# A change to a kernel

A Trainium2 kernel in raw Bass. Each change is traced through the code before it is run; then its result is given, and at the end why.

## The inputs

From the reference program:

~~~python
D_MODEL = 1024
BATCH = 1
SEQ = 512
DEPTH = 1
D_POOL = D_MODEL // 2
POOL_WINDOWS = (2, 4, 8, 16)
POOL_GROUP = D_POOL // len(POOL_WINDOWS)
D_GLA_V = D_MODEL // 2
GLA_HEADS = 4
GLA_DK = (D_GLA_V // 2) // GLA_HEADS
GLA_DV = D_GLA_V // GLA_HEADS
GLA_RANK = 16
GATE_NORM = 16.0
GLA_CHUNK = 64
D_IN = D_POOL + 2 * GLA_HEADS * GLA_DK + 2 * D_GLA_V + 2 * GLA_RANK
N_EXPERTS = 32
N_GROUPS = 4
EXPERTS_PER_GROUP = N_EXPERTS // N_GROUPS
TOP_K = 2
D_FF = 512
MOE_BLOCK = 512
EPS = 1e-6
kernel_name = "hybrid_pool_gla_groupmoe_adaln_encoder"
_drawn_inputs = setup_inputs
def setup_inputs(seed: int = 0) -> dict:
    key = jax.random.key(seed)
    ks = jax.random.split(key, 20)
    f32 = jnp.float32
    nrm = lambda k, shape, scale: jax.random.normal(k, shape, f32) * scale
    L, D = DEPTH, D_MODEL
    return {
        "x": nrm(ks[0], (BATCH, SEQ, D), 1.0),
        "c": nrm(ks[1], (BATCH, D), 1.0),
        "w_mod": nrm(ks[2], (L, D, 6 * D), 0.5 * D ** -0.5),
        "b_mod": nrm(ks[3], (L, 6 * D), 0.02),
        "w_in": nrm(ks[4], (L, D, D_IN), D ** -0.5),
        "w_pool": nrm(ks[5], (L, len(POOL_WINDOWS), POOL_GROUP, POOL_GROUP), POOL_GROUP ** -0.5),
        "pool_scale": 1.0 + nrm(ks[6], (L, D_POOL), 0.02),
        "w_gk_up": nrm(ks[7], (L, 2, GLA_RANK, GLA_HEADS * GLA_DK), GLA_RANK ** -0.5),
        "b_gk": nrm(ks[8], (L, 2, GLA_HEADS * GLA_DK), 0.1),
        "gla_norm_g": 1.0 + nrm(ks[9], (L, GLA_DV), 0.02),
        "w_out": nrm(ks[10], (L, D, D), D ** -0.5),
        "w_router": nrm(ks[11], (D, N_EXPERTS), D ** -0.5),
        "b_router": nrm(ks[12], (N_EXPERTS,), 0.01),
        "w1": nrm(ks[13], (L, N_EXPERTS, D, D_FF), D ** -0.5),
        "w3": nrm(ks[14], (L, N_EXPERTS, D, D_FF), D ** -0.5),
        "w2": nrm(ks[15], (L, N_EXPERTS, D_FF, D), D_FF ** -0.5),
        "final_g": 1.0 + nrm(ks[16], (D,), 0.02),
    }
def setup_inputs(seed=0):
    import zlib
    import numpy as np
    out = dict(_drawn_inputs(seed))
    spreads = {}
    factors = {'pool_scale': 5.452, 'b_gk': 4.255, 'gla_norm_g': 4.331, 'final_g': 2.869}
    for name, (base, spread) in spreads.items():
        noise = np.random.default_rng([zlib.crc32(name.encode()), seed]).standard_normal(out[name].shape)
        drawn = base * np.exp(spread * noise) if base else spread * noise
        out[name] = __import__('jax').numpy.asarray(drawn.astype(out[name].dtype))
    for name, factor in factors.items():
        out[name] = (out[name] * factor).astype(out[name].dtype)
    return out
~~~

## The kernel

This version passes the check below. Parts that the changes do not touch are left out, as marked.

~~~python
from contextlib import ExitStack
import numpy as np
import concourse.bass as bass
from concourse import mybir
F32 = mybir.dt.float32
F32R = mybir.dt.float32r
BF16 = mybir.dt.bfloat16
I32 = mybir.dt.int32
ALU = mybir.AluOpType
ACT = mybir.ActivationFunctionType
AX_X = mybir.AxisListType.X
P = 128
D = 1024
S = 512
KD = D // P
NT = S // P
DG = 512
WINDOWS = (2, 4, 8, 16)
HEADS, DK, DV = 4, 64, 128
RANK = 16
CHUNK = 64
NCH = S // CHUNK
GATE_NORM = 16.0
E_N, G_N, EPG = 32, 4, 8
DFF = 512
KF = DFF // P
EPS = 1e-6
CAP = 64
PAIRS = E_N // 2
ROUNDS = S // CAP
UNIT = 4096
SLOTS = 8
PRE_SLOTS = 4
UPP = 6
PPI = 4
ITERS = PAIRS // PPI
EXTRA_STEPS = 11
HALVES_FIRST = (0, 2, 4, 6, 1, 3, 5, 7)
EXTRA_UP = 6
EXTRA_AHEAD = EXTRA_STEPS - EXTRA_UP + 1
A_AHEAD = Y_AHEAD = 2
SC = dict(c=(0, 8), bmod=(8, 24), pscale=(24, 28), bgk=(28, 32), ng=(32, 33), eps=(33, 34))
SC_N = 34
CP = dict(ident=(0, 128), iota=(128, 192), off=(192, 200))
CP_N = 200
CT = dict(reset=(0, 512), ones=(512, 640), sel=(640, 768), lower=(768, 896), fold=(896, 928))
CT_N = 928
CM_N = 256
CE_N = 2 * 26
def pool_offsets():
    out, at, ed = [], 0, 0
    for w in WINDOWS:
        out.append((at, w // 2, ed))
        at += S + w - 1
        ed += w - 1
    return out, at, ed
POOL_AT, POOL_N, EDGE_N = pool_offsets()
# ... lines 58 to 82 left out
JOBS = ([f"mr{i}" for i in range(4)] + ["mcol"] + [f"xT{k}" for k in range(KD)]
# ... lines 84 to 94 left out
JOB = {n: i for i, n in enumerate(JOBS)}
assert len(JOB) == len(JOBS)
STREAM = (["m0", "m1", "m2", "m3", "u", "qk", "v", "g"] + [f"m{i}" for i in range(4, 12)] + ["wo0", "wo1"])
SU = {n: i for i, n in enumerate(STREAM)}
PRE_UNITS = len(STREAM)
SPLIT = ["u", "qk", "v", "g", "wo0", "wo1"]
DEPTH = 4
POOL_T = 2
LAST_JOB = ["u3", "k1", "v3", "g3", "wo03", "wo13"]
OUT_SCALAR = ([f"mr{i}" for i in range(4)] + [f"xT{k}" for k in range(KD)]
# ... lines 105 to 110 left out
OUT_VECTOR = (["mcol"] + [f"v{i}" for i in range(4)] + [f"mb{i}" for i in range(4, 8)]
# ... lines 112 to 116 left out
PRE_USES = [len(range(i, PRE_UNITS, PRE_SLOTS)) if i < PRE_SLOTS else 0 for i in range(SLOTS)]
def build(nc, A, out, g2_row, x1_row):
    ctx = ExitStack()
    with ctx:
        def sb(name, shape, dt=F32):
            return ctx.enter_context(nc.sbuf_tensor(name, shape, dt))
        def sem(name):
            return ctx.enter_context(nc.semaphore(name))
        first = (nc.sbuf_base + 63) // 64 * 64
        total = SLOTS * UNIT + 4 * UNIT + 3 * D + 960
        def place(name, at, shape, dt=F32):
            n = 1
            for d_ in shape[1:]:
                n *= d_
            assert at + n <= total or dt == BF16
            return nc.alloc_sbuf_tensor_at(name, shape, dt, offset=first + 4 * at)
        assert first + 4 * total <= nc.sbuf_usable_end
        X1, BIG, MID, LOW = (SLOTS * UNIT + i * UNIT for i in range(4))
        YA = SLOTS * UNIT + 4 * UNIT
# ... lines 136 to 156 left out
        extra_rows = place("extra_rows", YA, [P, D])
# ... lines 158 to 160 left out
        after = place("after", 4 * UNIT, [P, 2 * UNIT])
# ... lines 162 to 166 left out
        def take(n):
            at[0] += n
            assert at[0] <= 960
            return keep[:, at[0] - n:at[0]]
# ... lines 171 to 179 left out
        w_slot = take(2)
# ... lines 181 to 238 left out
        xg = low[:, 512:2560].rearrange("p (b k s) -> p b k s", b=2, k=KD)
        sil = low[:, 2560:3072]
# ... lines 241 to 245 left out
        bank = [ctx.enter_context(nc.psum_tensor(f"bank{i}", [P, 512], F32)) for i in range(8)]
        def sems(names):
            return [sem(n) for n in names.split()]
        landed = [sem(f"landed{i}") for i in range(SLOTS)]
# ... lines 250 to 255 left out
        h_parts, wr_parts, w_hi_ready, w_lo_ready, chunk_used = sems("h_parts wr_parts w_hi_ready w_lo_ready chunk_used")
        cat_hi_ready, cat_lo_ready, h2_hi_ready, h2_lo_ready, x1_saved = sems(
            "cat_hi_ready cat_lo_ready h2_hi_ready h2_lo_ready x1_saved")
        pads_zero, pooled, neg_abs, gate_exp, softplus, b_ready = sems("pads_zero pooled neg_abs gate_exp softplus b_ready")
        exp_ready, qe_ready, kd_ready, att_zero = sems("exp_ready qe_ready kd_ready att_zero")
        ss_done, ss_root, rst_ready, cat_ready, scaled, h2_scaled, h2_first, h2_ready, lgt_done, lgt_out, chosen, routed = sems(
            "ss_done ss_root rst_ready cat_ready scaled h2_scaled h2_first h2_ready lgt_done lgt_out chosen routed")
        g2_saved, moe_init, first_weights, sum_zero = sems("g2_saved moe_init first_weights sum_zero")
        rank_cols, p_ready, gath, rows_ready, turned, xg_ready, pt_psum, pt_ready, w_ready = sems(
            "rank_cols onehot_ready gathered rows_ready turned xg_ready pt_psum pt_ready w_ready")
        a_done, sil_ready, hid_ready, t_done, hidt_ready = sems(
            "up_done sil_ready hid_ready hid_transposed hidt_ready")
        y_done, yh_ready, yl_ready, c_done, acc_done = sems("down_done yh_ready yl_ready combined acc_done")
        extra, extra_vector, extra_down, extra_hi, extra_lo, extra_c = sems(
            "extra_step extra_vector extra_down extra_hi extra_lo extra_combined")
        fin_add, end_pool, fin_table = sems("fin_add end_pool fin_table")
        end_ready, tail_in, fin_mul, fin_ssq, fin_std, fin_rec, fin, stored = sems(
            "end_ready tail_in fin_mul fin_ssq fin_std fin_rec fin stored")
        block = ctx.enter_context(nc.Block())
        w_mod, w_in, w_out = A["w_mod"][0], A["w_in"][0], A["w_out"][0]
        def rows(w):
            return w.rearrange("(k p) n -> p k n", p=P)
        def unit(slot, k):
            return ring[:, slot, :].rearrange("p (k n) -> p k n", k=k)
        def pre_source(n):
            name = STREAM[n]
            if name[0] == "m":
                i = int(name[1:])
                return rows(w_mod)[:, :, i * 512:(i + 1) * 512]
            if name[:2] == "wo":
                i = int(name[2:])
                return rows(w_out)[:, :, i * 512:(i + 1) * 512]
            i = dict(u=0, qk=1, v=2, g=3)[name]
            return rows(w_in)[:, :, i * 512:(i + 1) * 512]
# ... lines 290 to 296 left out
        def landed_at(n, it):
            slot = n % SLOTS
            return 16 * (PRE_USES[slot] + n // SLOTS + 1) + 16 * 3 * it
        def full(eng, name):
            eng.wait_ge(job_done, JOB[name] + 1)
            return bank[JOB[name] % 8]
        def read_out(eng, name):
            if name in OUT_SCALAR:
                eng.wait_ge(out_scalar, OUT_SCALAR.index(name) + 1)
            else:
                eng.wait_ge(out_vector, OUT_VECTOR.index(name) + 1)
        def further_rounds(eng, p, extra_round):
            most = eng.value_load(count_i[0:1, bass.ds(p, 1)], min_val=0, max_val=S)
            with eng.If(most > CAP):
                extra_round(1)
                with eng.If(most > 2 * CAP):
                    with eng.Fori(2, ROUNDS) as r:
                        with eng.If(most > r * CAP):
                            extra_round(r)
        def used_up(eng, n):
            name = STREAM[n]
            if name in SPLIT:
                count = KD * (SPLIT.index(name) + 1)
                eng.wait_ge(w_hi_ready, count)
                eng.wait_ge(w_lo_ready, count)
            else:
                eng.wait_ge(job_done, JOB["mr" + name[1:]] + 1)
        @block.sync
        def _(sp):
# ... lines 326 to 334 left out
            def expert_unit(n, it):
                slot = n % SLOTS
                pair, k = n // UPP, n % UPP
                e = 2 * (PPI * it + pair) + k % 2
                w, kk = ((w1_r, KD), (w3_r, KD), (w2_r, KF))[k // 2]
                src = w[:, bass.ds(e, 1), :, :].rearrange("p e k n -> p (e k) n")
                sp.dma_start(unit(slot, kk), src).then_inc(landed[slot], 16)
# ... lines 342 to 347 left out
                    sp.dma_start(x1_row.rearrange("(t p) n -> p t n", p=P), x1[:, :, :]).then_inc(x1_saved, 16)
                    sp.wait_ge(job_done, JOB["wo13"] + 1)
                elif n == 6:
                    sp.wait_ge(routed, 1)
                    sp.wait_ge(job_done, len(JOBS))
                    sp.wait_ge(out_vector, len(OUT_VECTOR))
                expert_unit(n, 0)
            per = UPP * PPI
            extra_n = sp.alloc_register("sp_extra_rounds")
            sp.reg_mov(extra_n, 0)
            def slot_used_up(n, it):
                pair, k = (n - SLOTS) // UPP, (n - SLOTS) % UPP
                p = PPI * it + pair
                if k == 0:
                    further_rounds(sp, p, lambda r: sp.reg_add(extra_n, extra_n, 1))
                    rounds = sp.snap(extra_n)
                    sp.wait_ge(a_done, 2 * p + (1 + A_AHEAD))
                    sp.wait_ge(extra, rounds * EXTRA_STEPS + 1)
                elif k < 4:
                    sp.wait_ge(a_done, 2 * p + (1 + k // 2 + A_AHEAD))
                else:
                    sp.wait_ge(y_done, 2 * p + (2 + Y_AHEAD))
            with sp.Fori(0, ITERS - 1) as it:
                for n in range(SLOTS, SLOTS + per):
                    slot_used_up(n, it)
                    expert_unit(n, it)
            for n in range(SLOTS, per):
# ... lines 375 to 386 left out
        def h2_tile(eng, t):
            if t < POOL_T:
                eng.wait_ge(h2_first, t + 1)
            else:
                eng.wait_ge(h2_ready, t + 1 - POOL_T)
        def partial_bank(t):
            return bank[JOB[f"hT{t // 2}{t % 2}"] % 8]
        @block.tensor
        def _(pe):
            mm = nc.tensor.matmul
            todo = iter(JOBS)
            def start(name):
                assert next(todo) == name, name
                j = JOB[name]
                if j >= 8:
                    read_out(pe, JOBS[j - 8])
                return bank[j % 8]
            def slot_in(name, k=KD):
                n = SU[name]
                pe.wait_ge(landed[n % PRE_SLOTS], 16 * (n // PRE_SLOTS + 1))
                return unit(n % PRE_SLOTS, k)
            def mod_rows(i):
                b = start(f"mr{i}")
                w = slot_in(f"m{i}")
                for k in range(KD):
                    j = k % 4
                    last = mm(b[32 * j:32 * j + 32, :], cb[:, k, :], w[:, k, :], start=k < 4, stop=k >= 4,
                              tile_position=(0, 32 * j), skip_group_check=True)
                last.then_inc(job_done, 1)
# ... lines 416 to 418 left out
            def mod_columns(i0, i1):
                read_out(pe, f"mr{i1 // 4 - 1}")
                for i in range(i0, i1):
                    last = mm(columns[:, i:i + 1], modr[:, i * P:(i + 1) * P], sel[:, 0:1], start=True, stop=True)
                return last
            def x_transposed(k):
                b = start(f"xT{k}")
                for t in range(NT):
                    last = nc.tensor.transpose(b[:, t * P:(t + 1) * P], xn[:, t, k * P:(k + 1) * P], ident)
                last.then_inc(job_done, 1)
# ... lines 429 to 441 left out
            def three(out_, hi, lo, w_h, w_l, k, stop, stationary_w):
                for n, (x_, y_) in enumerate(((hi, w_h), (hi, w_l), (lo, w_h))):
                    lhs, rhs = (y_, x_) if stationary_w else (x_, y_)
                    last = mm(out_, lhs, rhs, start=k == 0 and n == 0, stop=stop and n == 2)
                return last
            def low_rank():
                b = start("r")
                pe.wait_ge(wr_parts, 1)
                for k in range(KD):
                    last = three(b[:, :], h_hi[:, k, :], h_lo[:, k, :], wr_hi[:, k, :], wr_lo[:, k, :], k, k == KD - 1, True)
                last.then_inc(job_done, 1)
            def product(unit_name, names, a_hi, a_lo, stationary_w, ready=None):
                banks = []
                for k in range(KD):
# ... lines 456 to 491 left out
            def mod_pair(i):
                for j in (i, i + 1):
                    mod_rows(j)
                for j in (i, i + 1):
                    b = start(f"mb{j}")
                    read_out(pe, f"mr{j}")
                    mm(b[:, :], sel, mrow[:, j % 2, :], start=True, stop=True).then_inc(job_done, 1)
# ... lines 499 to 559 left out
            def sums_of_squares():
                read_out(pe, "mb11")
                for h in range(HEADS):
                    read_out(pe, f"o{h}")
                    last = mm(squares[32 * h:32 * h + 32, :], ones[:, 0:32], sq[:, h, :], start=True, stop=True,
                              tile_position=(0, 32 * h), skip_group_check=True)
                last.then_inc(ss_done, 1)
            def norms_spread():
                pe.wait_ge(rst_ready, 1)
                for h in range(HEADS):
                    b = norm_banks[h]
                    r_ = slice(32 * h, 32 * h + 32)
                    mm(b[:, :], sel[r_, :], rst[r_, :], start=True, stop=True, tile_position=(32 * h, 0)).then_inc(job_done, 1)
            def cat_parts(k):
                pe.wait_ge(cat_hi_ready, k + 1)
                pe.wait_ge(cat_lo_ready, k + 1)
            def cat_parts_and_norms(k):
                if k == 1:
                    sums_of_squares()
                elif k == 3:
                    norms_spread()
                cat_parts(k)
# ... lines 582 to 588 left out
            def router(t):
                read_out(pe, f"hT{t}1")
                for k in range(KD):
                    j = k % 4
                    last = mm(partial_bank(t)[32 * j:32 * j + 32, 0:P], wrt[:, k, :], h2t[:, k, t * P:(t + 1) * P],
                              start=k < 4, stop=k >= 4, tile_position=(0, 32 * j), skip_group_check=True)
                last.then_inc(lgt_done, 1)
            def logits(t):
                pe.wait_ge(lgt_out, t + 1)
                return mm(lg[:, t * E_N:(t + 1) * E_N], logits_t[:, t * P:(t + 1) * P], fold, start=True, stop=True)
# ... lines 599 to 628 left out
            SUM_BANKS = (TB, CA, Y0, Y1)
            EXTRA_BANKS = (TB, CA, A1, A3, G0, G1, Y0, Y1)
            extra_n = pe.alloc_register("pe_extra_rounds")
            pe.reg_mov(extra_n, 0)
            def gather(done=None):
                for hf, g in ((0, G0), (1, G1)):
                    c = slice(hf * 512, (hf + 1) * 512)
                    for t in range(NT):
                        mm(g[:, :], onehot_t[:, t, :], h2_hi[:, t, c], start=t == 0, stop=False)
                        last = mm(g[:, :], onehot_t[:, t, :], h2_lo[:, t, c], start=False, stop=t == NT - 1)
                    if done is not None:
                        last.then_inc(done, 1)
                return last
            def turn_rows(rows_, done=None):
                for k in range(KD):
                    g = (G0, G1)[k // 4]
                    last = nc.tensor.transpose(g[:, (k % 4) * P:(k % 4 + 1) * P], rows_[:, k * P:(k + 1) * P], ident)
                    if done is not None and k % 4 == 3:
                        last.then_inc(done, 1)
                return last
            def slots_to_partitions():
                for t in range(NT):
                    nc.tensor.transpose(CA[:, t * P:(t + 1) * P], onehot[:, t, :], ident)
                for e in range(2):
                    for t in range(NT):
                        last = mm(A1[e * CAP:(e + 1) * CAP, 0:1], onehot[:, t, e * CAP:(e + 1) * CAP],
                                  gw_pair[:, t, e:e + 1], start=t == 0, stop=t == NT - 1)
                return last
            def up_product(n0, xb, w):
                bk = (A1, A3)[w]
                for k in range(KD):
                    for e in range(2):
                        n = n0 + 2 * w + e
                        last = mm(bk[e * CAP:(e + 1) * CAP, :], xb[:, k, e * CAP:(e + 1) * CAP],
                                  unit(n % SLOTS, KD)[:, k, :], start=k == 0, stop=k == KD - 1)
                return last
            def down_half(n0, hf):
                bk = (Y0, Y1)[hf]
                for k in range(KF):
                    for e in range(2):
                        n = n0 + 4 + e
                        last = mm(bk[e * CAP:(e + 1) * CAP, :], hid_t[:, k, e * CAP:(e + 1) * CAP],
                                  unit(n % SLOTS, KF)[:, k, hf * 512:(hf + 1) * 512],
                                  start=k == 0, stop=k == KF - 1)
                return last
            def combine_group(g, pt, bk):
                t, hf = g // 2, g % 2
                c = slice(hf * 512, (hf + 1) * 512)
                mm(bk[:, :], slot_tok[:, pt, t * P:(t + 1) * P], y_hi[:, c], start=True, stop=False)
                return mm(bk[:, :], slot_tok[:, pt, t * P:(t + 1) * P], y_lo[:, c], start=False, stop=True)
            def combine(p, pt, groups):
                for g in groups:
                    if g == 0:
                        pe.wait_ge(yh_ready, 2 * p + 2)
                        pe.wait_ge(yl_ready, 2 * p + 2)
                        pe.wait_ge(pt_ready, p + 2)
                        pe.wait_ge(hidt_ready, p + 1)
                    elif g >= 4:
                        pe.wait_ge(acc_done, 8 * p + (g - 3))
                    combine_group(g, pt, SUM_BANKS[g % 4]).then_inc(c_done, 1)
            def next_gather(q, first=False):
                pe.wait_ge(p_ready, q + 1)
                if not first:
                    pe.wait_ge(xg_ready, 2 * q)
                gather(gath)
                if not first:
                    pe.wait_ge(acc_done, 8 * q)
                    pe.wait_ge(sil_ready, q)
                else:
                    pe.wait_ge(first_weights, 1)
                    pe.wait_ge(routed, 1)
                slots_to_partitions().then_inc(pt_psum, 1)
            def next_turn(q):
                pe.wait_ge(rows_ready, 2 * q + 2)
                turn_rows(xg_rows, turned)
# ... lines 704 to 707 left out
            def pair(it, j, last_pair=False):
# ... lines 709 to 712 left out
                for w in range(2):
                    if w == 1:
                        pe.wait_ge(hid_ready, p + 1)
                    for e in range(2):
                        n = n0 + 2 * w + e
                        pe.wait_ge(landed[n % SLOTS], landed_at(n, it))
                    up_product(n0, xg[:, j % 2], w).then_inc(a_done, 1)
                    combine(p, (j + 1) % 2, range(4 * w, 4 * w + 4))
                def extra_round(r):
                    done = pe.snap(extra_n)
                    b0 = done * EXTRA_STEPS + EXTRA_AHEAD
                    pe.wait_ge(hid_ready, p + 2)
                    pe.wait_ge(acc_done, 8 * p + 8)
                    for e in range(2):
                        n = n0 + 4 + e
                        pe.wait_ge(landed[n % SLOTS], landed_at(n, it))
                    pe.wait_ge(extra, b0 + 1)
                    gather()
                    slots_to_partitions().then_inc(extra, 1)
                    pe.wait_ge(extra, b0 + 3)
                    turn_rows(extra_rows).then_inc(extra, 1)
                    pe.wait_ge(extra, b0 + 5)
                    up_product(n0, xg[:, (j + 1) % 2], 0)
                    up_product(n0, xg[:, (j + 1) % 2], 1).then_inc(extra, 1)
                    pe.wait_ge(extra, b0 + 8)
                    for k in range(KF):
                        last = nc.tensor.transpose(TB[:, k * P:(k + 1) * P], hid_x[:, k * P:(k + 1) * P], ident)
                    last.then_inc(extra, 1)
                    pe.wait_ge(extra, b0 + 10)
                    for hf in range(2):
                        down_half(n0, hf).then_inc(extra_down, 1)
                    for i, g in enumerate(HALVES_FIRST):
                        if i % 4 == 0:
                            pe.wait_ge(extra_lo, done * 2 + (i // 4 + 1))
                        last = combine_group(g, (j + 1) % 2, EXTRA_BANKS[i])
                        if i % 2:
                            last.then_inc(extra_c, 1)
                    pe.wait_ge(extra, b0 + EXTRA_STEPS)
                    pe.reg_add(extra_n, extra_n, 1)
                further_rounds(pe, p, extra_round)
                pe.wait_ge(hid_ready, p + 2)
# ... lines 754 to 763 left out
                pe.wait_ge(acc_done, 8 * p + 8)
                down_half(n0, 0).then_inc(y_done, 1)
                if not last_pair:
                    next_turn(p + 1)
                down_half(n0, 1).then_inc(y_done, 1)
            with pe.Fori(0, ITERS - 1) as it:
                for j in range(PPI):
# ... lines 771 to 775 left out
            for i, g in enumerate(HALVES_FIRST):
                if i % 4 == 0:
                    pe.wait_ge(yh_ready, 2 * PAIRS + 1 + i // 4)
                    pe.wait_ge(yl_ready, 2 * PAIRS + 1 + i // 4)
                combine_group(g, (PAIRS + 1) % 2, EXTRA_BANKS[i]).then_inc(c_done, 1)
        def part_free(eng, c):
            if c >= DEPTH:
                u, k = divmod(c - DEPTH, KD)
                if k < KD - 1:
                    eng.wait_ge(chunk_used, (KD - 1) * u + k + 1)
                else:
                    eng.wait_ge(job_done, JOB[LAST_JOB[u]] + 1)
        def raw_chunk(c):
            slot = SU[SPLIT[c // KD]] % PRE_SLOTS
            return unit(slot, KD)[:, c % KD, :]
        @block.scalar
        def _(act):
# ... lines 793 to 795 left out
            act.wait_ge(cols_in, 16)
            a(cs, col["c"], ACT.Silu).then_inc(cs_ready, 1)
            for t in range(NT):
                act.wait_ge(x_in[t], 16)
# ... lines 800 to 802 left out
            for i in range(4):
                b = full(act, f"mr{i}")
                nc.scalar.copy(modr[:, i * 512:(i + 1) * 512], b[:, :]).then_inc(out_scalar, 1)
            act.dma_start(wr_raw, A["wr"]).then_inc(wr_in, 16)
            act.dma_start(wup.rearrange("p d c -> p (d c)"), A["wup"]).then_inc(small_in, 16)
# ... lines 808 to 812 left out
            def high_parts(c0, c1):
                for c in range(c0, c1):
                    n = SU[SPLIT[c // KD]]
                    if SPLIT[c // KD][0] == "w":
                        act.wait_ge(scaled, c - 4 * KD + 1)
                    elif c % KD == 0 or c == c0:
                        act.wait_ge(landed[n % PRE_SLOTS], 16 * (n // PRE_SLOTS + 1))
                    part_free(act, c)
                    nc.scalar.copy(w_hi[:, c % DEPTH, :], raw_chunk(c)).then_inc(w_hi_ready, 1)
            read_out(act, "mcol")
            for k in range(KD):
# ... lines 824 to 831 left out
            for g in range(4):
                b = full(act, f"u{g}")
                o, left, _ = POOL_AT[g]
                nc.scalar.copy(up[:, o + left:o + left + S], b[:, :]).then_inc(out_scalar, 1)
            b = full(act, "r")
            nc.scalar.copy(r_t, b[0:2 * RANK, :]).then_inc(out_scalar, 1)
            high_parts(12, 20)
            for i, name in enumerate(("q0", "q1", "k0", "k1")):
                b = full(act, name)
                dst = (q_s, q_s, k_s, k_s)[i][:, i % 2, :]
                a(dst, b[:, :], ACT.Copy, scale=DK ** -0.5 if i < 2 else 1.0).then_inc(out_scalar, 1)
            for i in range(4):
                b = full(act, f"gk{i}")
# ... lines 845 to 858 left out
            for h in range(HEADS):
                b = full(act, f"g{h}")
                a(g_s[:, h, :], b[:, :], ACT.Silu).then_inc(out_scalar, 1)
            act.wait_ge(b_ready, 4)
            def decays(i):
                d, pr = i // 2, i % 2
                a(qe[:, d, pr, :], bb[:, d, pr, :], ACT.Exp, scale=1.0 / GATE_NORM).then_inc(exp_ready, 1)
                a(ke[:, d, pr, :], bb[:, d, pr, :], ACT.Exp, scale=-1.0 / GATE_NORM).then_inc(exp_ready, 1)
                whole = bb[:, d, pr, :].rearrange("p (c n) -> p c n", n=CHUNK)[:, :, (CHUNK - 1) if d == 0 else 0]
                a(decay[:, i, :], whole, ACT.Exp, scale=1.0 / GATE_NORM).then_inc(exp_ready, 1)
            def mod_part(i):
                b = full(act, f"mr{i}")
                if i >= 6:
                    act.wait_ge(job_done, JOB[f"mb{i - 2}"] + 1)
                nc.scalar.copy(mrow[:, i % 2, :], b[:, :]).then_inc(out_scalar, 1)
            for i in range(4):
                decays(i)
                mod_part(4 + i)
            for i in range(4):
                b = full(act, f"kdt{i // 2}{i % 2}")
                if i == 0:
                    act.wait_ge(kd_ready, 4)
                nc.scalar.copy(kdtok[:, i // 2, i % 2, :, :].rearrange("p t c -> p (t c)"), b[:, :]).then_inc(out_scalar, 1)
            for i in range(8, 12):
                mod_part(i)
            def high_cat(k):
                nc.scalar.copy(cat_hi[k // 4][:, k % 4, :], cat[:, k, :]).then_inc(cat_hi_ready, 1)
            read_out(act, "yp3")
            act.wait_ge(job_done, JOB["upd111"] + 1)
# ... lines 888 to 909 left out
            def partial_sums(t):
                act.wait_ge(lgt_done, t + 1)
                c = slice(t * P, (t + 1) * P)
                nc.scalar.copy(logits_t[:, c], partial_bank(t)[:, 0:P]).then_inc(lgt_out, 1)
            for t in range(NT):
                for hf in range(2):
                    b = full(act, f"hT{t}{hf}")
                    dst = h2t[:, 4 * hf:4 * hf + 4, t * P:(t + 1) * P]
                    nc.scalar.copy(dst, b[:, :].rearrange("p (k t) -> p k t", k=4)).then_inc(out_scalar, 1)
                if t > 0:
                    partial_sums(t - 1)
            partial_sums(NT - 1)
            b = full(act, "lg")
            a(rt_s.rearrange("p t e -> p (t e)"), b[:, 0:NT * E_N], ACT.Sigmoid).then_inc(out_scalar, 1)
            A1, A3, TB, Y0, Y1, G0, G1, CA = bank
            extra_n = act.alloc_register("act_extra_rounds")
            act.reg_mov(extra_n, 0)
            def take_rows(to, done, gate=None):
                for hf, g in ((0, G0), (1, G1)):
                    if gate is not None:
                        act.wait_ge(gath, gate + hf)
                    ins = nc.scalar.copy(to[:, hf * 512:(hf + 1) * 512], g[:, :])
                    if done is not None:
                        ins.then_inc(done, 1)
            def take_turned(buf, hf):
                return nc.scalar.copy(xg[:, buf, 4 * hf:4 * hf + 4, :].rearrange("p k s -> p (k s)"), (G0, G1)[hf][:, :])
            def gathered(q, buf, first=False):
                take_rows(xg_rows, rows_ready, 2 * q + 1)
                act.wait_ge(pt_psum, q + 1)
                if not first:
                    act.wait_ge(c_done, 8 * q)
                nc.scalar.copy(slot_tok[:, buf, :], CA[:, :]).then_inc(pt_ready, 1)
                if not first:
                    act.wait_ge(yl_ready, 2 * q)
                nc.scalar.copy(w_slot[:, buf:buf + 1], A1[:, 0:1]).then_inc(w_ready, 1)
            def turned_rows(q, buf, first=False):
                if not first:
                    act.wait_ge(a_done, 2 * q)
                for hf in range(2):
                    act.wait_ge(turned, 2 * q + hf + 1)
                    take_turned(buf, hf).then_inc(xg_ready, 1)
            def take_down(buf, hf):
                return a(y_hi[:, hf * 512:(hf + 1) * 512], (Y0, Y1)[hf][:, :], ACT.Copy, scale=w_slot[:, buf:buf + 1])
# ... lines 953 to 955 left out
            def pair(it, j, last_pair=False):
                p = it * PPI + j
                act.wait_ge(a_done, 2 * p + 1 + A_AHEAD)
                act.wait_ge(hid_ready, p + 1)
                a(sil, A1[:, :], ACT.Silu).then_inc(sil_ready, 1)
                def extra_round(r):
                    done = act.snap(extra_n)
                    b0 = done * EXTRA_STEPS + EXTRA_AHEAD
                    nb = (j + 1) % 2
                    act.wait_ge(extra, b0 + 2)
                    take_rows(extra_rows, None)
                    nc.scalar.copy(slot_tok[:, nb, :], CA[:, :])
                    nc.scalar.copy(w_slot[:, nb:nb + 1], A1[:, 0:1]).then_inc(extra, 1)
                    act.wait_ge(extra, b0 + 4)
                    take_turned(nb, 0)
                    take_turned(nb, 1).then_inc(extra, 1)
                    act.wait_ge(extra, b0 + 6)
                    a(sil, A1[:, :], ACT.Silu).then_inc(extra, 1)
                    act.wait_ge(extra, b0 + 9)
                    nc.scalar.copy(hid_t.rearrange("p k s -> p (k s)"), TB[:, :]).then_inc(extra, 1)
                    for hf in range(2):
                        act.wait_ge(extra_down, done * 2 + (hf + 1))
                        take_down(nb, hf).then_inc(extra_hi, 1)
                    act.reg_add(extra_n, extra_n, 1)
                further_rounds(act, p, extra_round)
                act.wait_ge(t_done, p + 1)
                act.wait_ge(y_done, 2 * p + Y_AHEAD)
                nc.scalar.copy(hid_t.rearrange("p k s -> p (k s)"), TB[:, :]).then_inc(hidt_ready, 1)
                if last_pair:
                    act.wait_ge(c_done, 8 * p + 8)
                    for hf in range(2):
                        c = slice(hf * 512, (hf + 1) * 512)
                        act.wait_ge(end_ready, hf + 1)
                        nc.scalar.copy(y_hi[:, c], y_end[:, c]).then_inc(yh_ready, 1)
                    return
                gathered(p + 1, (j + 1) % 2)
                act.wait_ge(y_done, 2 * p + 1 + Y_AHEAD)
                take_down(j % 2, 0).then_inc(yh_ready, 1)
                turned_rows(p + 1, (j + 1) % 2)
                act.wait_ge(y_done, 2 * p + 2 + Y_AHEAD)
                take_down(j % 2, 1).then_inc(yh_ready, 1)
            with act.Fori(0, ITERS - 1) as it:
                for j in range(PPI):
# ... lines 999 to 1009 left out
        def _(dve):
            v = nc.vector
            n_chain = [0]
            def link(ins):
                n_chain[0] += 1
                ins.then_inc(vector_chain, 1)
                dve.wait_ge(vector_chain, n_chain[0])
            dve.wait_ge(cs_ready, 1)
# ... lines 1018 to 1020 left out
            for t in range(NT):
                v.tensor_scalar(xn[:, t, :], x1[:, t, :], rstd[:, t:t + 1], None, ALU.mult).then_inc(xn_ready, 1)
            b = full(dve, "mcol")
            link(v.tensor_tensor(modc, b[:, 0:16], col["bmod"], ALU.add))
            v.tensor_scalar(modc[:, 8:16], modc[:, 8:16], 1.0, None, ALU.add).then_inc(out_vector, 1)
            def low_weights(c0, c1):
                for c in range(c0, c1):
                    dve.wait_ge(w_hi_ready, c + 1)
                    v.tensor_tensor(w_lo[:, c % DEPTH, :], raw_chunk(c), w_hi[:, c % DEPTH, :].bitcast(F32),
                                    ALU.subtract).then_inc(w_lo_ready, 1)
# ... lines 1031 to 1050 left out
            for i in range(4):
# ... lines 1052 to 1056 left out
                else:
                    ins = v.tensor_tensor_scan(t[:, ::-1], reset, y[:, ::-1], 0.0, ALU.mult, ALU.add)
                ins.then_inc(b_ready, 1)
            low_weights(24, 28)
            for t in range(NT):
# ... lines 1062 to 1065 left out
            def decayed(i):
                d, pr = i // 2, i % 2
                dve.wait_ge(exp_ready, 3 * i + 3)
                v.tensor_tensor(qe[:, d, pr, :], qe[:, d, pr, :], q_s[:, pr, :], ALU.mult)
                v.tensor_tensor(ke[:, d, pr, :], ke[:, d, pr, :], k_s[:, pr, :], ALU.mult).then_inc(qe_ready, 1)
                dve.wait_ge(qe_ready, i + 1)
                v.tensor_tensor(kd[:, d, pr, :].rearrange("p (c n) -> p c n", n=CHUNK),
                                ke[:, d, pr, :].rearrange("p (c n) -> p c n", n=CHUNK),
                                decay[:, i, :].unsqueeze(2).to_broadcast([P, NCH, CHUNK]), ALU.mult).then_inc(kd_ready, 1)
            def mod_row(i):
                b = full(dve, f"mb{i}")
                c = slice((i % 2) * 512, (i % 2 + 1) * 512)
                bias = bias_b[:, (i - 4) * 512:(i - 3) * 512]
                if i < 10:
                    v.scalar_tensor_tensor((g1b, sh2b, sc2b)[(i - 4) // 2][:, c], b[:, :], 1.0 if i in (8, 9) else 0.0, bias,
                                           ALU.add, ALU.add).then_inc(out_vector, 1)
                else:
                    v.tensor_tensor(g2row[:, c], b[0:1, :], bias[0:1, :], ALU.add).then_inc(out_vector, 1)
# ... lines 1084 to 1106 left out
            for d in range(2):
                for pr in range(2):
                    full(dve, f"upd{d}{pr}0")
                    full(dve, f"upd{d}{pr}1")
                    def upd(n):
                        bk = bank[JOB[f"upd{d}{pr}{n % 2}"] % 8]
                        return bk[:, (n // 2) * P:(n // 2 + 1) * P]
                    order = list(range(NCH - 1)) if d == 0 else list(range(NCH - 1, 0, -1))
                    for i, n in enumerate(order):
# ... lines 1116 to 1123 left out
                        else:
                            ins.then_inc(out_vector, 2)
            mod_row(10)
            mod_row(11)
            def low_cat(k):
                dve.wait_ge(cat_hi_ready, k + 1)
                v.tensor_tensor(cat_lo[k // 4][:, k % 4, :], cat[:, k, :], cat_hi[k // 4][:, k % 4, :].bitcast(F32),
                                ALU.subtract).then_inc(cat_lo_ready, 1)
# ... lines 1132 to 1146 left out
            def residual(hf, t):
                b = full(dve, f"wo{hf}{t}")
                c = slice(hf * 512, (hf + 1) * 512)
                return v.tensor_tensor(x1[:, t, c], x1[:, t, c], b[:, :], ALU.add).then_inc(out_vector, 1)
# ... lines 1151 to 1162 left out
                    v.tensor_tensor(h2[:, t, :], h2[:, t, :], sh2b, ALU.add).then_inc(h2_ready, 1)
            for t in range(NT):
                h2_tile(dve, t)
                v.tensor_copy(h2_hi[:, t, :], h2[:, t, :]).then_inc(h2_hi_ready, 1)
            dve.wait_ge(x1_saved, 16)
            for t in range(POOL_T, NT):
                dve.wait_ge(h2_hi_ready, t + 1)
                v.tensor_tensor(h2_lo[:, t, :], h2[:, t, :], h2_hi[:, t, :].bitcast(F32), ALU.subtract).then_inc(h2_lo_ready, 1)
            for s_, n_ in ((a_done, A_AHEAD), (y_done, Y_AHEAD), (hid_ready, 1), (hidt_ready, 1), (pt_ready, 1),
                           (yh_ready, 2), (yl_ready, 2), (extra, EXTRA_AHEAD)):
                dve.sem_inc(s_, n_)
            dve.sem_inc(moe_init, 1)
            v.memset(rankm[:, :, E_N:E_N + 2], 0.0)
            v.memset(gwt[:, :, E_N:E_N + 2], 0.0)
            dve.wait_ge(keep_in, 48)
            read_out(dve, "lg")
            gview = lambda z: z.rearrange("p t (g e) -> p t g e", g=G_N)
            big4 = [P, NT, G_N, EPG]
            iota_g = iota32[:, 0:G_N].unsqueeze(1).to_broadcast([P, NT, G_N])
# ... lines 1182 to 1187 left out
            link(v.tensor_tensor(rt_gs, rt_srt[:, :, :, 0], rt_srt[:, :, :, 1], ALU.add))
            def first_of(onehot_out, values, target, n, iota_n, taken=None):
                link(v.tensor_tensor(onehot_out, values, target.unsqueeze(2).to_broadcast([P, NT, n]), ALU.is_equal))
                link(v.scalar_tensor_tensor(onehot_out, onehot_out, -100.0, iota_n, ALU.mult, ALU.add))
                if taken is not None:
                    link(v.scalar_tensor_tensor(onehot_out, taken, 1000.0, onehot_out, ALU.mult, ALU.add))
                link(v.tensor_reduce(rt_m, onehot_out, AX_X, ALU.min))
                link(v.tensor_tensor(onehot_out, onehot_out, rt_m.unsqueeze(2).to_broadcast([P, NT, n]), ALU.is_equal))
# ... lines 1196 to 1214 left out
            SUM_BANKS = (TB, CA, Y0, Y1)
            EXTRA_BANKS = (TB, CA, A1, A3, G0, G1, Y0, Y1)
            extra_n = dve.alloc_register("dve_extra_rounds")
            dve.reg_mov(extra_n, 0)
            iota8 = iota.unsqueeze(1).to_broadcast([P, NT * 2, CAP])
            def one_hot(q, off, cols_ready, cols_count, weights=True):
                v.tensor_scalar(rank_pair, rankm[:, :, bass.ds(2 * q, 2)], off, None, ALU.add).then_inc(cols_ready, 1)
                if weights:
                    v.tensor_copy(gw_pair, gwt[:, :, bass.ds(2 * q, 2)])
                dve.wait_ge(cols_ready, cols_count)
                return v.tensor_tensor(onehot_t[:, :, :].rearrange("p t (e s) -> p (t e) s", e=2),
                                       rank_pair.rearrange("p t e -> p (t e)").unsqueeze(2).to_broadcast([P, NT * 2, CAP]),
                                       iota8, ALU.is_equal)
            def low_part(buf, hf):
                c = slice(hf * 512, (hf + 1) * 512)
                return v.scalar_tensor_tensor(y_lo[:, c], (Y0, Y1)[hf][:, :], w_slot[:, buf:buf + 1], y_hi[:, c].bitcast(F32),
                                              ALU.mult, ALU.subtract)
            def add_group(g, bk):
                t, hf = g // 2, g % 2
                c = slice(hf * 512, (hf + 1) * 512)
                return v.tensor_tensor(acc[:, t, c], acc[:, t, c], bk[:, :], ALU.add)
            def add_up(p, groups):
                for g in groups:
                    dve.wait_ge(c_done, 8 * p + g + 1)
                    add_group(g, SUM_BANKS[g % 4]).then_inc(acc_done, 1)
            dve.wait_ge(job_done, len(JOBS))
            dve.wait_ge(out_scalar, len(OUT_SCALAR))
            one_hot(0, 0.0, rank_cols, 1, weights=False).then_inc(p_ready, 1)
            link(v.tensor_tensor(gwt[:, :, 0:E_N], rt_a, rt_s, ALU.mult))
            link(v.tensor_reduce(rt_m, gwt[:, :, 0:E_N], AX_X, ALU.add))
# ... lines 1245 to 1249 left out
            def at_the_end(p, j):
# ... lines 1251 to 1258 left out
                for hf in range(2):
                    c = slice(hf * 512, (hf + 1) * 512)
                    dve.wait_ge(y_done, 2 * p + 1 + hf + Y_AHEAD)
                    v.scalar_tensor_tensor(y_end[:, c], (Y0, Y1)[hf][:, :], w_slot[:, j % 2:j % 2 + 1], tail_g2[:, c],
                                           ALU.mult, ALU.mult).then_inc(end_ready, 1)
                    dve.wait_ge(yh_ready, 2 * p + 3 + hf)
                    v.tensor_tensor(y_lo[:, c], y_end[:, c], y_hi[:, c].bitcast(F32), ALU.subtract).then_inc(yl_ready, 1)
                dve.wait_ge(fin_add, 2)
            def pair(it, j, last_pair=False):
                p = it * PPI + j
                if not last_pair:
                    dve.wait_ge(pt_psum, p + 1)
                    one_hot(p + 1, 0.0, rank_cols, p + 2).then_inc(p_ready, 1)
                add_up(p, range(4))
                dve.wait_ge(a_done, 2 * p + 2 + A_AHEAD)
                dve.wait_ge(sil_ready, p + 1)
                v.tensor_tensor(hid, sil, A3[:, :], ALU.mult).then_inc(hid_ready, 1)
                add_up(p, range(4, 8))
                def extra_round(r):
                    done = dve.snap(extra_n)
                    b0 = done * EXTRA_STEPS + EXTRA_AHEAD
                    nb = (j + 1) % 2
                    dve.wait_ge(p_ready, p + (1 if last_pair else 2))
                    dve.wait_ge(pt_psum, p + 1)
                    off = offs[:, r:r + 1] if isinstance(r, int) else offs[:, bass.ds(r, 1)]
                    one_hot(p, off, extra_vector, 2 * done + 1).then_inc(extra, 1)
                    dve.wait_ge(extra, b0 + 7)
                    v.tensor_tensor(hid_x, sil, A3[:, :], ALU.mult).then_inc(extra, 1)
                    for hf in range(2):
                        dve.wait_ge(extra_hi, done * 2 + (hf + 1))
                        low_part(nb, hf).then_inc(extra_lo, 1)
                    for i, g in enumerate(HALVES_FIRST):
                        if i % 2 == 0:
                            dve.wait_ge(extra_c, done * 4 + (i // 2 + 1))
                        ins = add_group(g, EXTRA_BANKS[i])
                    if last_pair:
                        ins.then_inc(extra, 1)
                        dve.sem_inc(extra_vector, 1)
                    else:
                        one_hot(p + 1, 0.0, extra_vector, 2 * done + 2).then_inc(extra, 1)
                    dve.wait_ge(extra, b0 + EXTRA_STEPS)
                    dve.reg_add(extra_n, extra_n, 1)
                further_rounds(dve, p, extra_round)
                if last_pair:
                    at_the_end(p, j)
                    return
                for hf in range(2):
                    dve.wait_ge(yh_ready, 2 * p + 3 + hf)
                    low_part(j % 2, hf).then_inc(yl_ready, 1)
            with dve.Fori(0, ITERS - 1) as it:
                for j in range(PPI):
# ... lines 1310 to 1324 left out
        def _(pool):
            g_ = nc.gpsimd
            n_chain = [0]
            def link(ins):
                n_chain[0] += 1
                ins.then_inc(pool_chain, 1)
                pool.wait_ge(pool_chain, n_chain[0])
            pool.wait_ge(job_done, JOB["mcol"] + 1)
# ... lines 1333 to 1356 left out
            def with_g1(c0, c1):
                for c in range(c0, c1):
                    if c % KD == 0:
                        n = SU[SPLIT[c // KD]]
                        pool.wait_ge(landed[n % PRE_SLOTS], 16 * (n // PRE_SLOTS + 1))
                    hf = c // KD - 4
                    w = raw_chunk(c)
                    g_.tensor_tensor(w, w, g1b[:, hf * 512:(hf + 1) * 512], ALU.mult).then_inc(scaled, 1)
# ... lines 1365 to 1389 left out
def kernel(**inputs):
# ... lines 1391 to 1397 left out
    def columns(v):
        return v.reshape(-1, P).T
# ... lines 1400 to 1411 left out
    arrays.update(const_keep=cp, const_tmp=ct, masks=cm, iota32=i32)
    nc = _bacc.Bacc("TRN2", target_bir_lowering=False, num_devices=1)
    A = {}
    for n in arrays:
        arrays[n] = _np.ascontiguousarray(arrays[n])
        A[n] = nc.dram_tensor(f"in_{n}", arrays[n].shape, _mybir.dt.from_np(arrays[n].dtype), kind="ExternalInput").ap()
    out = nc.dram_tensor("out_0", (1, S, D), F32, kind="ExternalOutput").ap()
    g2_row = nc.dram_tensor("g2_row", (1, D), F32, kind="Internal").ap()
    x1_row = nc.dram_tensor("x1_rows", (S, D), F32, kind="Internal").ap()
# ... lines 1421 to 1424 left out
~~~

## The check

Each version is built for the chip and then run in the instruction-level simulator with its race detector on. The run must end, and the outputs must be finite and agree with the reference within bounds. A version can fail by a data race, a semaphore race, a deadlock, NaN or inf, wrong values, a read of memory that it has not written, or a refusal by the build. The simulator fills memory that was never written with NaN and refuses most reads of bytes that still belong to an earlier tile.

## Change 1, to the kernel above

~~~diff
--- before.py
+++ after.py
@@ -34,7 +34,7 @@
 UPP = 6
 PPI = 4
 ITERS = PAIRS // PPI
-EXTRA_STEPS = 11
+EXTRA_STEPS = 10
 HALVES_FIRST = (0, 2, 4, 6, 1, 3, 5, 7)
 EXTRA_UP = 6
 EXTRA_AHEAD = EXTRA_STEPS - EXTRA_UP + 1
@@ -266,6 +266,7 @@
         a_done, sil_ready, hid_ready, t_done, hidt_ready = sems(
             "up_done sil_ready hid_ready hid_transposed hidt_ready")
         y_done, yh_ready, yl_ready, c_done, acc_done = sems("down_done yh_ready yl_ready combined acc_done")
+        extra_a1, extra_sil = sems("extra_a1 extra_silu")
         extra, extra_vector, extra_down, extra_hi, extra_lo, extra_c = sems(
             "extra_step extra_vector extra_down extra_hi extra_lo extra_combined")
         fin_add, end_pool, fin_table = sems("fin_add end_pool fin_table")
@@ -354,15 +355,19 @@
                 expert_unit(n, 0)
             per = UPP * PPI
             extra_n = sp.alloc_register("sp_extra_rounds")
-            sp.reg_mov(extra_n, 0)
+            sp.reg_mov(extra_n, 1)
             def slot_used_up(n, it):
                 pair, k = (n - SLOTS) // UPP, (n - SLOTS) % UPP
                 p = PPI * it + pair
                 if k == 0:
                     further_rounds(sp, p, lambda r: sp.reg_add(extra_n, extra_n, 1))
+                if k in (0, 2):
                     rounds = sp.snap(extra_n)
-                    sp.wait_ge(a_done, 2 * p + (1 + A_AHEAD))
-                    sp.wait_ge(extra, rounds * EXTRA_STEPS + 1)
+                    sp.wait_ge(a_done, 2 * p + (1 + k // 2 + A_AHEAD))
+                    if k == 0:
+                        sp.wait_ge(extra_a1, rounds)
+                    else:
+                        sp.wait_ge(extra, rounds * EXTRA_STEPS - (EXTRA_STEPS - 1))
                 elif k < 4:
                     sp.wait_ge(a_done, 2 * p + (1 + k // 2 + A_AHEAD))
                 else:
@@ -732,13 +737,13 @@
                     pe.wait_ge(extra, b0 + 3)
                     turn_rows(extra_rows).then_inc(extra, 1)
                     pe.wait_ge(extra, b0 + 5)
-                    up_product(n0, xg[:, (j + 1) % 2], 0)
+                    up_product(n0, xg[:, (j + 1) % 2], 0).then_inc(extra_a1, 1)
                     up_product(n0, xg[:, (j + 1) % 2], 1).then_inc(extra, 1)
-                    pe.wait_ge(extra, b0 + 8)
+                    pe.wait_ge(extra, b0 + 7)
                     for k in range(KF):
                         last = nc.tensor.transpose(TB[:, k * P:(k + 1) * P], hid_x[:, k * P:(k + 1) * P], ident)
                     last.then_inc(extra, 1)
-                    pe.wait_ge(extra, b0 + 10)
+                    pe.wait_ge(extra, b0 + 9)
                     for hf in range(2):
                         down_half(n0, hf).then_inc(extra_down, 1)
                     for i, g in enumerate(HALVES_FIRST):
@@ -924,13 +929,14 @@
             A1, A3, TB, Y0, Y1, G0, G1, CA = bank
             extra_n = act.alloc_register("act_extra_rounds")
             act.reg_mov(extra_n, 0)
-            def take_rows(to, done, gate=None):
+            def take_rows(to, done=None, gate=None):
                 for hf, g in ((0, G0), (1, G1)):
                     if gate is not None:
                         act.wait_ge(gath, gate + hf)
                     ins = nc.scalar.copy(to[:, hf * 512:(hf + 1) * 512], g[:, :])
                     if done is not None:
                         ins.then_inc(done, 1)
+                return ins
             def take_turned(buf, hf):
                 return nc.scalar.copy(xg[:, buf, 4 * hf:4 * hf + 4, :].rearrange("p k s -> p (k s)"), (G0, G1)[hf][:, :])
             def gathered(q, buf, first=False):
@@ -963,15 +969,15 @@
                     b0 = done * EXTRA_STEPS + EXTRA_AHEAD
                     nb = (j + 1) % 2
                     act.wait_ge(extra, b0 + 2)
-                    take_rows(extra_rows, None)
+                    take_rows(extra_rows).then_inc(extra, 1)
                     nc.scalar.copy(slot_tok[:, nb, :], CA[:, :])
-                    nc.scalar.copy(w_slot[:, nb:nb + 1], A1[:, 0:1]).then_inc(extra, 1)
+                    nc.scalar.copy(w_slot[:, nb:nb + 1], A1[:, 0:1])
                     act.wait_ge(extra, b0 + 4)
                     take_turned(nb, 0)
                     take_turned(nb, 1).then_inc(extra, 1)
-                    act.wait_ge(extra, b0 + 6)
-                    a(sil, A1[:, :], ACT.Silu).then_inc(extra, 1)
-                    act.wait_ge(extra, b0 + 9)
+                    act.wait_ge(extra_a1, done + 2)
+                    a(sil, A1[:, :], ACT.Silu).then_inc(extra_sil, 1)
+                    act.wait_ge(extra, b0 + 8)
                     nc.scalar.copy(hid_t.rearrange("p k s -> p (k s)"), TB[:, :]).then_inc(extra, 1)
                     for hf in range(2):
                         act.wait_ge(extra_down, done * 2 + (hf + 1))
@@ -1169,7 +1175,7 @@
                 dve.wait_ge(h2_hi_ready, t + 1)
                 v.tensor_tensor(h2_lo[:, t, :], h2[:, t, :], h2_hi[:, t, :].bitcast(F32), ALU.subtract).then_inc(h2_lo_ready, 1)
             for s_, n_ in ((a_done, A_AHEAD), (y_done, Y_AHEAD), (hid_ready, 1), (hidt_ready, 1), (pt_ready, 1),
-                           (yh_ready, 2), (yl_ready, 2), (extra, EXTRA_AHEAD)):
+                           (yh_ready, 2), (yl_ready, 2), (extra, EXTRA_AHEAD), (extra_a1, 1)):
                 dve.sem_inc(s_, n_)
             dve.sem_inc(moe_init, 1)
             v.memset(rankm[:, :, E_N:E_N + 2], 0.0)
@@ -1282,8 +1288,14 @@
                     dve.wait_ge(pt_psum, p + 1)
                     off = offs[:, r:r + 1] if isinstance(r, int) else offs[:, bass.ds(r, 1)]
                     one_hot(p, off, extra_vector, 2 * done + 1).then_inc(extra, 1)
-                    dve.wait_ge(extra, b0 + 7)
+                    dve.wait_ge(extra_sil, done + 1)
+                    dve.wait_ge(extra, b0 + 6)
                     v.tensor_tensor(hid_x, sil, A3[:, :], ALU.mult).then_inc(extra, 1)
+                    if last_pair:
+                        dve.sem_inc(extra_vector, 1)
+                    else:
+                        dve.wait_ge(extra, b0 + 8)
+                        one_hot(p + 1, 0.0, extra_vector, 2 * done + 2)
                     for hf in range(2):
                         dve.wait_ge(extra_hi, done * 2 + (hf + 1))
                         low_part(nb, hf).then_inc(extra_lo, 1)
@@ -1291,11 +1303,7 @@
                         if i % 2 == 0:
                             dve.wait_ge(extra_c, done * 4 + (i // 2 + 1))
                         ins = add_group(g, EXTRA_BANKS[i])
-                    if last_pair:
-                        ins.then_inc(extra, 1)
-                        dve.sem_inc(extra_vector, 1)
-                    else:
-                        one_hot(p + 1, 0.0, extra_vector, 2 * done + 2).then_inc(extra, 1)
+                    ins.then_inc(extra, 1)
                     dve.wait_ge(extra, b0 + EXTRA_STEPS)
                     dve.reg_add(extra_n, extra_n, 1)
                 further_rounds(dve, p, extra_round)
~~~

### Trace

1. The diff, in order.
- `EXTRA_STEPS` 11 -> 10, so `EXTRA_AHEAD` goes from 6 to 10-6+1 = 5.
- New semaphores `extra_a1` and `extra_sil`.
- SP: `extra_n` starts at 1. The k==0 wait moves to `extra_a1`, and k==2 gains a wait on `extra`.
- PE: up product 0 increments `extra_a1`; the waits 8 and 10 become 7 and 9.
- ACT: `take_rows` returns its last copy, and that copy carries step 3. The `slot_tok` and `w_slot` copies carry no increment. Silu waits on `extra_a1` and increments `extra_sil`. The wait 9 becomes 8.
- DVE: `extra_a1` is seeded with 1. `hid_x` waits on `extra_sil` and b0+6. The second `one_hot` moves up behind b0+8. The last add increments `extra`.

2. Does the new count close? With b0 = 10*done+5, the increments are:
- +1 DVE `one_hot`, +2 PE slots, +3 ACT rows, +4 PE turn, +5 ACT turned.
- +6 PE up 1, +7 DVE `hid_x`, +8 PE transposes, +9 ACT `hid_t`, +10 DVE last add.

The seed is 5, so the first round runs 5 to 15 and the next has b0 = 15. Each incrementer first waits for the preceding value: PE on +1, ACT on +2, PE on +3, ACT on +4, PE on +5, DVE on +6, PE on +7, ACT on +8. PE waits +9 before the down halves, and their `extra_down`, `extra_hi`, `extra_lo`, `extra_c` chain precedes the +10. The increments are totally ordered, and each wait has one increment that can meet it.

3. `extra_a1`: seed 1, plus one per round. Round done=0 makes it 2, and ACT waits done+2 = 2. Round 1: 3 against 3. The seed comes from DVE before its `moe_init`, and the PE increments follow DVE's step +1, so the order is fixed. `extra_sil` has no seed; done+1 is 1 in the first round, written only by ACT. Both agree.

4. Is a ring slot released too early by SP? `extra_n` is 1 + D, where D counts all rounds so far, those of the current pair included, because `further_rounds` runs at k==0 before the snap. k==0 waits `extra_a1` >= D+1, the value after the D-th up product 0. With three rounds in a pair, SP counts all three, so w1 is not replaced while round 2 or 3 still needs it. k==1 follows on the same queue. k==2 waits `(D+1)*10 - 9` = 10D+1. After the D-th up product 1, `extra` is (D-1)*10+5+6 = 10D+1, an exact match. D=0 gives 1, met by the seed of 5. D=4 gives 41 = 35+6. k==3 follows k==2. k 4 and 5 wait `y_done`, which the main down halves raise after the rounds. In the last iteration n runs 8 to 23, so n-8 reaches 15, pair 2 with k=3, under the same rules.

5. Could SP's waits close a cycle? While SP waits at k==0 of pair p, units up to n0+7 are already issued, so PE's `landed` waits for n0+4 and n0+5 can be met. The lines after `for n in range(SLOTS, per)` are not visible and nothing is assumed from them.

6. ACT now releases PE before reading CA and A1. After +3 PE runs `turn_rows`, which writes G0 and G1, while ACT reads CA for `slot_tok` and A1 for `w_slot`. These are different banks. The next write to A1 is up product 0 behind `pe.wait_ge(extra, b0 + 5)`. The +5 sits on `take_turned(nb, 1)`, which ACT issues after both copies; the ACT queue is strict FIFO in the Trainium skill's PSUM page, and the passing code already relies on a later copy's increment covering an earlier one, as in `take_turned(nb, 0)`. CA is next written by a combine group much later. No overlap remains.

7. Same-engine read of `w_slot`: `take_down` reads it as a scale pointer on ACT. The Trainium skill's VectorE page says such an operand is read stale by the next op when no semaphore stands between. Here +5 follows the `w_slot` copy, PE waits for it, and its `extra_a1` is waited on by ACT before the silu. The chain stands in between. DVE's `low_part` reads `w_slot` behind `extra_hi`, and PE reads `slot_tok` behind `extra_lo`; both are later than +5.

8. `extra_rows`: two ACT copies, the increment on the second. PE's b0+3 covers both, and G0/G1 have been read before `turn_rows` overwrites them.

9. Silu reads A1 while PE writes A3. The banks differ, and the PSUM page's collision rule is per bank and quadrant. Last reader of `sil`: the previous `hid` or `hid_x` on DVE, which precedes DVE's +1, and ACT waited +2. DVE reads `sil` after `extra_sil` and A3 after +6. In the next pair ACT writes `sil` again; it had waited +8, which PE raised after +7, so the `hid_x` read is finished. PE's later write to A1 also lies behind +7, hence behind `extra_sil`.

10. The moved `one_hot(p + 1, ...)`. It writes `rank_pair`, `gw_pair` and `onehot_t`. PE's readers of these bytes in this round are `gather` and `slots_to_partitions`, finished at +2, and the transposes of `hid_x`, which lies on the bytes of `onehot_t`, finished at +8; the write comes after +8. Down and combine use `hid_t`, `slot_tok`, `y_hi`, `y_lo`, not the one-hot. DVE's own reader of `rank_pair`, the first `is_equal`, carries +1, and DVE has waited +6 since.

11. The second `is_equal` has no increment now. Who reads its output first? Either PE's next gather after `pe.wait_ge(extra, b0 + EXTRA_STEPS)`, or it is overwritten by the next round's `one_hot`. +10 is on the last `add_group`, later on the strict FIFO DVE queue, and DVE waits +10 too. So the p+1 selection is in place for the next gather. With a further round, `one_hot(p, off)` rewrites it and that round's second `one_hot` restores p+1.

12. `extra_vector`: round done adds 2*done+1 by the first `rank_pair`, already waited for, then 2*done+2 by the second or by `sem_inc`. With done=0 the values are 1, 2; with done=1 they are 3, 4. In the last pair the `sem_inc` follows the wait for 2*done+1, so it cannot be taken for that increment.

13. Can the early `one_hot` stall the round? It waits +8, which needs only `hid_x`, issued just before. ACT's +9 and `extra_hi` do not depend on it. PE's combine waits `extra_lo`, issued after it. It moves on.

14. PSUM at the down and combine stage: the combine writes A1, A3, G0, G1 after `extra_lo`, which is after ACT's `extra_hi`, so silu and `take_turned` reads are finished. Y0 and Y1 are combine banks 6 and 7, behind `extra_lo` >= 2*done+2.

15. Build: two more semaphores and more `snap` calls on SP. The full semaphore count and register use cannot be formed from the visible lines; the growth is small. Starting `extra_n` at 1 keeps `rounds * 10 - 9` at 1 or above.

16. Weighing: no fault was found. The riskiest new access is ACT's late read of A1 for `w_slot` beside PE's progress; `pe.wait_ge(extra, b0 + 5)` before `up_product(..., 0)` closes it. Second is the early slot release, closed by SP counting every round first. What remains is the unseen SP tail and the builder's handling of the new expression. A pass is expected.

Verdict before the run: it passes the check (chance of passing: 88 in 100).

### Result

The version passed the check.

## Why change 1 passed

A near version failed with a semaphore race:

~~~text
SemaphoreRace: PE (I-4560) increments semaphore 185:extra_step from 12 to 13 and is not ordered after SP (I-592)'s wait for it >= 12, which can be met by Activation (I-6808) (incremented it to 12) and also by this update: on hardware the wait may pass after either.
~~~

From that version to this one:

~~~diff
--- before.py
+++ after.py
@@ -35,5 +35,5 @@
 PPI = 4
 ITERS = PAIRS // PPI
-EXTRA_STEPS = 11
+EXTRA_STEPS = 10
 HALVES_FIRST = (0, 2, 4, 6, 1, 3, 5, 7)
 EXTRA_UP = 6
@@ -267,5 +267,5 @@
             "up_done sil_ready hid_ready hid_transposed hidt_ready")
         y_done, yh_ready, yl_ready, c_done, acc_done = sems("down_done yh_ready yl_ready combined acc_done")
-        extra_a1 = sem("extra_a1")
+        extra_a1, extra_sil = sems("extra_a1 extra_silu")
         extra, extra_vector, extra_down, extra_hi, extra_lo, extra_c = sems(
             "extra_step extra_vector extra_down extra_hi extra_lo extra_combined")
@@ -356,5 +356,5 @@
             per = UPP * PPI
             extra_n = sp.alloc_register("sp_extra_rounds")
-            sp.reg_mov(extra_n, 0)
+            sp.reg_mov(extra_n, 1)
             def slot_used_up(n, it):
                 pair, k = (n - SLOTS) // UPP, (n - SLOTS) % UPP
@@ -365,5 +365,8 @@
                     rounds = sp.snap(extra_n)
                     sp.wait_ge(a_done, 2 * p + (1 + k // 2 + A_AHEAD))
-                    sp.wait_ge(extra, rounds * EXTRA_STEPS + (1 + k // 2))
+                    if k == 0:
+                        sp.wait_ge(extra_a1, rounds)
+                    else:
+                        sp.wait_ge(extra, rounds * EXTRA_STEPS - (EXTRA_STEPS - 1))
                 elif k < 4:
                     sp.wait_ge(a_done, 2 * p + (1 + k // 2 + A_AHEAD))
@@ -737,9 +740,9 @@
                     up_product(n0, xg[:, (j + 1) % 2], 0).then_inc(extra_a1, 1)
                     up_product(n0, xg[:, (j + 1) % 2], 1).then_inc(extra, 1)
-                    pe.wait_ge(extra, b0 + 8)
+                    pe.wait_ge(extra, b0 + 7)
                     for k in range(KF):
                         last = nc.tensor.transpose(TB[:, k * P:(k + 1) * P], hid_x[:, k * P:(k + 1) * P], ident)
                     last.then_inc(extra, 1)
-                    pe.wait_ge(extra, b0 + 10)
+                    pe.wait_ge(extra, b0 + 9)
                     for hf in range(2):
                         down_half(n0, hf).then_inc(extra_down, 1)
@@ -973,7 +976,7 @@
                     take_turned(nb, 0)
                     take_turned(nb, 1).then_inc(extra, 1)
-                    act.wait_ge(extra_a1, done + 1)
-                    a(sil, A1[:, :], ACT.Silu).then_inc(extra, 1)
-                    act.wait_ge(extra, b0 + 9)
+                    act.wait_ge(extra_a1, done + 2)
+                    a(sil, A1[:, :], ACT.Silu).then_inc(extra_sil, 1)
+                    act.wait_ge(extra, b0 + 8)
                     nc.scalar.copy(hid_t.rearrange("p k s -> p (k s)"), TB[:, :]).then_inc(extra, 1)
                     for hf in range(2):
@@ -1173,5 +1176,5 @@
                 v.tensor_tensor(h2_lo[:, t, :], h2[:, t, :], h2_hi[:, t, :].bitcast(F32), ALU.subtract).then_inc(h2_lo_ready, 1)
             for s_, n_ in ((a_done, A_AHEAD), (y_done, Y_AHEAD), (hid_ready, 1), (hidt_ready, 1), (pt_ready, 1),
-                           (yh_ready, 2), (yl_ready, 2), (extra, EXTRA_AHEAD)):
+                           (yh_ready, 2), (yl_ready, 2), (extra, EXTRA_AHEAD), (extra_a1, 1)):
                 dve.sem_inc(s_, n_)
             dve.sem_inc(moe_init, 1)
@@ -1286,10 +1289,11 @@
                     off = offs[:, r:r + 1] if isinstance(r, int) else offs[:, bass.ds(r, 1)]
                     one_hot(p, off, extra_vector, 2 * done + 1).then_inc(extra, 1)
-                    dve.wait_ge(extra, b0 + 7)
+                    dve.wait_ge(extra_sil, done + 1)
+                    dve.wait_ge(extra, b0 + 6)
                     v.tensor_tensor(hid_x, sil, A3[:, :], ALU.mult).then_inc(extra, 1)
                     if last_pair:
                         dve.sem_inc(extra_vector, 1)
                     else:
-                        dve.wait_ge(extra, b0 + 9)
+                        dve.wait_ge(extra, b0 + 8)
                         one_hot(p + 1, 0.0, extra_vector, 2 * done + 2)
                     for hf in range(2):
~~~

The most fragile place is the step count on `extra`, once up product 0 has its own signal.

In the near version ACT waited only for `extra_a1` before silu, and silu incremented `extra`. PE's up product 1 also incremented `extra`. Nothing ordered those two. With `EXTRA_STEPS = 11` the seed is 6, so `extra` stands at 11 after the first round's turned rows, and the two increments make 12 and 13 in either order. SP's k == 0 wait, `rounds * EXTRA_STEPS + (1 + k // 2)`, is 12 for one round. The message shows this: Activation made 12, PE made 13, and the wait for 12 could be met by either.

The passing version moves silu off the counter with `a(sil, A1[:, :], ACT.Silu).then_inc(extra_sil, 1)`. Ten steps remain, each ordered after the one before: steps 2 to 9 by a direct wait on `extra`, the tenth through the `extra_down`, `extra_hi`, `extra_lo`, `extra_c` chain that starts after PE's wait for the ninth. After D rounds, SP's first wait is `extra_a1` at D + 1, which only the D-th up product 0 can meet, or DVE's seed when D = 0. Its k == 2 wait is 10D + 1, which is 10(D - 1) + 5 + 6, up product 1's own step. DVE joins the two signals with `dve.wait_ge(extra_sil, done + 1)` and `dve.wait_ge(extra, b0 + 6)`.

The rule that a wait must not be open to being met by one increment and also by another that is not ordered after it comes from the message.

The trace in hindsight. The forecast was right. Step 2 decided it: it listed all ten increments with the waits that order them and found them totally ordered. Steps 3 and 4 checked the values of the waits that replace the near version's wait open to two increments: `extra_a1` at D + 1 and `extra` at 10D + 1, with 41 = 35 + 6 for D = 4.

Step 4's claim that the last iteration follows the same rules rests on the left-out loop body, which step 5 admits. The pass settles step 15's doubts about the build and, for the simulated run, the unseen SP tail. It settles nothing about the chip.

To carry over. When one step of a shared step counter is split so that two engines work side by side, list every increment with the wait before it, and where two increments can swap under any engine's wait, order them, move one of them off the counter to its own semaphore, or change that wait so that only one set of increments can meet it. Then recompute the seed, the step total and every offset.
